# A change to a kernel

A Trainium2 kernel in raw Bass. Each change is traced through the code before it is run; then its result is given, and at the end why.

## The inputs

From the reference program:

~~~python
D_MODEL = 1024
BATCH = 1
SEQ = 512
DEPTH = 1
HEAD_DIM = 64
N_HEADS_SB = 8
N_HEADS_DSA = 8
N_HEADS_IDX = 8
D_IDX = 64
TOPK_MAX = 256
D_FF = 2816
Q_BLOCK = 128
N_MOD = 9
RMS_EPS = 1e-6
W_SB = N_HEADS_SB * HEAD_DIM
W_DSA = N_HEADS_DSA * HEAD_DIM
IN_SIZES = (W_SB, W_SB, W_SB,
            W_DSA, HEAD_DIM, HEAD_DIM,
            N_HEADS_IDX * D_IDX, D_IDX,
            N_HEADS_IDX)
D_IN = int(sum(IN_SIZES))
SPLIT_POINTS = tuple(int(v) for v in np.cumsum(IN_SIZES)[:-1])
kernel_name = "hybrid_stickbreaking_dsa_macaron_block"
_drawn_inputs = setup_inputs
def setup_inputs(seed: int = 0) -> dict:
    key = jax.random.key(seed)
    ks = jax.random.split(key, 24)
    f32 = jnp.float32
    def dense(k, shape, fan_in, mult=1.0):
        return jax.random.normal(k, shape, f32) * (mult * fan_in ** -0.5)
    def gain(k, shape):
        return 1.0 + 0.05 * jax.random.normal(k, shape, f32)
    L, D = DEPTH, D_MODEL
    return {
        "x": jax.random.normal(ks[0], (BATCH, SEQ, D), f32),
        "c": jax.random.normal(ks[1], (BATCH, D), f32),
        "w_ada": dense(ks[2], (L, D, N_MOD * D), D, 0.5),
        "b_ada": 0.02 * jax.random.normal(ks[3], (L, N_MOD * D), f32),
        "g_ffn1": gain(ks[4], (L, D)),
        "w1_ffn1": dense(ks[5], (L, D, D_FF), D),
        "w3_ffn1": dense(ks[6], (L, D, D_FF), D),
        "w2_ffn1": dense(ks[7], (L, D_FF, D), D_FF),
        "g_mix": gain(ks[8], (L, D)),
        "w_in": dense(ks[9], (L, D, D_IN), D),
        "g_q_dsa": gain(ks[10], (L, HEAD_DIM)),
        "g_k_dsa": gain(ks[11], (L, HEAD_DIM)),
        "w_proj_sb": dense(ks[12], (L, W_SB, D), W_SB),
        "w_proj_dsa": dense(ks[13], (L, W_DSA, D), W_DSA),
        "w_gate": dense(ks[14], (L, D, 2 * D), D),
        "b_gate": 0.02 * jax.random.normal(ks[15], (L, 2 * D), f32),
        "w_out": dense(ks[16], (L, D, D), D),
        "g_ffn2": gain(ks[17], (L, D)),
        "w1_ffn2": dense(ks[18], (L, D, D_FF), D),
        "w3_ffn2": dense(ks[19], (L, D, D_FF), D),
        "w2_ffn2": dense(ks[20], (L, D_FF, D), D_FF),
    }
def setup_inputs(seed=0):
    import zlib
    import numpy as np
    out = dict(_drawn_inputs(seed))
    spreads = {}
    factors = {'g_ffn1': 5.166,
     'g_mix': 2.901,
     'g_q_dsa': 8.0,
     'g_k_dsa': 8.0,
     'b_gate': 34.906,
     'g_ffn2': 7.79}
    for name, (base, spread) in spreads.items():
        noise = np.random.default_rng([zlib.crc32(name.encode()), seed]).standard_normal(out[name].shape)
        drawn = base * np.exp(spread * noise) if base else spread * noise
        out[name] = __import__('jax').numpy.asarray(drawn.astype(out[name].dtype))
    for name, factor in factors.items():
        out[name] = (out[name] * factor).astype(out[name].dtype)
    return out
~~~

## The kernel

This version passes the check below. Parts that the changes do not touch are left out, as marked.

~~~python
from contextlib import ExitStack
import concourse.bass as bass
from concourse import mybir
F32 = mybir.dt.float32
F32R = mybir.dt.float32r
BF16 = mybir.dt.bfloat16
ACT = mybir.ActivationFunctionType
ALU = mybir.AluOpType
AX = mybir.AxisListType
P = 128
D = 1024
S = 512
KD = D // P
NB = S // P
F = 2816
KF = F // P
HD = 64
NH = 8
TOPK = 128
EPS = 1e-6
UP_PAIRS = KF // 2
FFN_UNITS = 3 * UP_PAIRS
SLOT = 2112
# ... lines 24 to 27 left out
XC = HD + HD + HD + NH
U_X = FFN_UNITS
U_QD = U_X + 1
# ... lines 31 to 34 left out
U_GATE = U_VSB + 2
U_PROJ = U_GATE + 8
U_OUT = U_PROJ + 4
U_FFN2 = U_OUT + 4
U_END = U_FFN2 + FFN_UNITS
C_BADA, C_G, C_BGATE, C_C, C_GQ, C_GK, C_END = 0, 72, 96, 112, 120, 121, 122
HEAD_COLS = 2 * D
GROUPS = (9 * D - HEAD_COLS) // 512
LOOP_GROUPS = UP_PAIRS
REST = GROUPS - LOOP_GROUPS
SHIFT_MACS = 7
# ... lines 46 to 52 stand in the diff
S_OFF = {1: 0, 2: 256, 3: 640}
R_OFF = {0: 0, 1: 128, 2: 384, 3: 768}
ROUNDS = TOPK // 8
HALVES = ((slice(0, HD), slice(HD, P)), (slice(HD, P), slice(0, HD)))
# ... lines 57 to 63 stand in the diff
def tile_at(u, t):
    return before(u) + t + 1
def layer_kernel(nc, x, c, w_ada, b_ada, g_ffn1, w1_ffn1, w3_ffn1, w2_ffn1, g_mix, w_in, g_q_dsa, g_k_dsa,
                 w_proj_sb, w_proj_dsa, w_gate, b_gate, w_out, g_ffn2, w1_ffn2, w3_ffn2, w2_ffn2, out):
    ctx = ExitStack()
    with ctx:
# ... lines 70 to 83 left out
        n_hi = sb("n_hi", [P, KD, S], F32R)
        n_at = place[0]
        n_lo = sb("n_lo", [P, KD, S], F32R)
        nx = sb("nx", [P, KD, S], at=n_at)
        raw = [sb(f"raw{i}", [P, SLOT]) for i in range(2)]
        w_hi = [sb(f"w_hi{i}", [P, SLOT], F32R) for i in range(2)]
        w_lo = [sb(f"w_lo{i}", [P, SLOT], F32R) for i in range(2)]
# ... lines 91 to 98 left out
        share = sb("share", [P, P])
        rows = sb("rows", [C_END, P])
        cols = sb("cols", [P, C_END])
        mod = sb("mod", [P, 9 * KD])
        nscale = sb("nscale", [P, 3, KD])
        half_gate = sb("half_gate", [P, 2, KD])
        sc = sb("sc", [P, KD])
        eps = sb("eps", [P, 1])
# ... lines 107 to 119 left out
        nt = sb("nt", [P, 2, S])
        ssq = sb("ssq", [P, S])
# ... lines 122 to 124 left out
        mid_hi = sb("mid_hi", [P, KF, S], F32R)
        mid_lo = sb("mid_lo", [P, KF, S], F32R)
# ... lines 127 to 167 left out
        ps = ctx.enter_context(nc.psum_tensor("ps", [P, 8, S], F32))
# ... lines 169 to 186 left out
        mod_done = sem("mod_done")
        coef = sem("coef")
        raw_in = [sem(f"raw_in{i}") for i in range(2)]
        hi_done, lo_done = sem("hi_done"), sem("lo_done")
        tiles = sem("tiles")
        silu_done, mul_done = sem("silu_done"), sem("mul_done")
        mid_hi_done, mid_lo_done = sem("mid_hi_done"), sem("mid_lo_done")
        h_done = sem("h_done")
        sq_done, ssq_done = sem("sq_done"), sem("ssq_done")
        sum_done, std_done, rstd_done = sem("sum_done"), sem("std_done"), sem("rstd_done")
        nx_done, n_hi_done, n_lo_done = sem("nx_done"), sem("n_hi_done"), sem("n_lo_done")
# ... lines 198 to 219 left out
        gy_done, gz_done, mg_done, mg_hi_done, mg_lo_done = (
            sem(v) for v in ("gy_done", "gz_done", "mg_done", "mg_hi_done", "mg_lo_done"))
        h_t, out_copy = sem("h_t"), sem("out_copy")
        out_in = [sem(f"out_in{i}") for i in range(4)]
        def cols_unit(w, c0, n=256):
            return w[:, c0:c0 + n].rearrange("(k p) n -> p k n", p=P)
        def rows_unit(w, r0, c0, n):
            k = 2048 // n
            return w[r0:r0 + k * P, c0:c0 + n].rearrange("(k p) n -> p k n", p=P)
# ... lines 229 to 231 left out
        def middle_unit(u):
# ... lines 233 to 236 left out
            if u < U_KSB:
                return cols_unit(win, Q_SB + 256 * (u - U_QSB))
            if u < U_VSB:
                return cols_unit(win, K_SB + 256 * (u - U_KSB))
            if u < U_GATE:
                return rows_unit(win, 4 * P * (u - U_VSB), V_SB, 512)
            if u < U_PROJ:
                return cols_unit(wg, 256 * (u - U_GATE))
# ... lines 245 to 255 stand in the diff
            return KD * XC if u == U_X else 2048
        def in_parts(u):
            return 16 * 4 if u == U_X else 16
        def arrived(u):
            extra = in_parts(U_X) - 16 if u % 2 == U_X % 2 and u >= U_X else 0
# ... lines 261 to 263 left out
        def _(sp):
            def load(u, src, n):
                if u >= 2:
                    sp.wait_ge(lo_done, u - 1)
# ... lines 268 to 275 left out
            def ffn(f):
                w1, w3, w2 = ffn_w[f]
                u0 = (0, U_FFN2)[f]
# ... lines 279 to 287 left out
                with sp.Fori(1, UP_PAIRS) as i:
                    sp.wait_ge(lo_done, i * 2 + (u0 - 1))
                    sp.dma_start(raw_as(u0, 256), w1v[bass.ds(i, 1)].rearrange("a p k n -> (a p) k n")
                                 ).then_inc(raw_in[u0 % 2], 16)
                    sp.wait_ge(lo_done, i * 2 + u0)
                    sp.dma_start(raw_as(u0 + 1, 256), w3v[bass.ds(i, 1)].rearrange("a p k n -> (a p) k n")
                                 ).then_inc(raw_in[(u0 + 1) % 2], 16)
                w2v = w2.rearrange("(t k p) n -> t p k n", p=P, k=2)
                u1 = u0 + 2 * UP_PAIRS
                load(u1, w2v[0], 1024)
                with sp.Fori(0, (UP_PAIRS - 1) // 2) as i:
                    for r in range(2):
                        sp.wait_ge(lo_done, i * 2 + (u1 + r))
                        sp.dma_start(raw_as(u1 + 1 + r, 1024),
                                     w2v[bass.ds(i * 2 + (1 + r), 1)].rearrange("a p k n -> (a p) k n")
                                     ).then_inc(raw_in[(u1 + 1 + r) % 2], 16)
            ffn(0)
            sp.wait_ge(lo_done, U_X - 1)
            xr = raw[U_X % 2][:, 0:KD * XC].rearrange("p (k n) -> p k n", n=XC)
            for at, c0, c1 in ((0, K_D, K_D + HD), (HD, V_D, V_D + HD), (2 * HD, W_I, W_END),
                               (2 * HD + NH, K_I, K_I + HD)):
# ... lines 309 to 315 stand in the diff
                sp.dma_start(out_view[m], outb[:, o % 4]).then_inc(out_in[o % 4], 16)
            for i in range(4):
                sp.wait_ge(out_in[i], 16 * KD // 4)
        @block.gpsimd
        def _(pool):
# ... lines 321 to 327 left out
            g.memset(eps[:], EPS).then_inc(consts, 1)
            g.memset(share[:], 1.0 / D).then_inc(consts, 1)
# ... lines 330 to 343 left out
            def ada_load(gr, n, wait):
                if wait is not None:
# ... lines 346 to 349 left out
            pool.wait_ge(rstd_done, 1)
            for m in range(KD):
                pool.wait_ge(xg_done, m + 1)
                g.tensor_tensor(nx[:, m, :], nx[:, m, :], ssq[:], ALU.mult).then_inc(nx_done, 1)
            pool.wait_ge(shift_in[KD - 1], 16)
            for n in range(4):
                ada_load(0, n, 2 * n - 2 if n >= 2 else None)
# ... lines 357 to 374 stand in the diff
            g.affine_select(out=R[:, 0:P], in_=dist[:, 0:P], compare_op=ALU.is_ge, fill=NEG, base=0,
                            pattern=[[-1, P]], channel_multiplier=1).then_inc(consts, 1)
            for gr in range(LOOP_GROUPS, GROUPS):
                for n in range(4):
                    ada_load(gr, n, 8 * gr + 2 * n - 2)
            for n, i in enumerate((1, 2, 3)):
                pool.wait_ge(score_add, NH * (n + 1))
# ... lines 382 to 388 stand in the diff
            a.preload_act_table(ACT.Silu)
            dma_rows = [(C_G, 8, g_ffn1[0].rearrange("(r q) -> r q", q=P)),
# ... lines 391 to 398 left out
            def hi(u):
                act.wait_ge(raw_in[u % 2], arrived(u))
                if u >= 2:
                    act.wait_ge(tiles, before(u - 1))
                n = size(u)
                a.activation(w_hi[u % 2][:, 0:n], raw[u % 2][:, 0:n], ACT.Copy).then_inc(hi_done, 1)
            def hi_in_loop(i, u, signals):
# ... lines 406 to 425 stand in the diff
                with act.Fori(0, UP_PAIRS) as i:
                    hi_in_loop(i, u0 + 1, 4)
                    for t in range(2):
                        act.wait_ge(tiles, i * 4 + tile_at(u0, t))
                        act.wait_ge(mid_lo_done, i * 2 + (j0 + t + 1))
                        a.activation(nt[:, t, :], ps[:, t, :], ACT.Silu).then_inc(silu_done, 1)
# ... lines 432 to 436 left out
                    for t in range(2):
                        act.wait_ge(mul_done, i * 2 + (j0 + t + 3))
                        a.activation(mid_hi[:, bass.ds(i * 2 + t, 1), :], nt[:, t:t + 1, :], ACT.Copy).then_inc(mid_hi_done, 1)
# ... lines 440 to 444 left out
            a.activation(sc[:], cols[:, C_C:C_C + KD], ACT.Silu).then_inc(silu_c, 1)
            a.preload_act_table(ACT.Sqrt)
            for m in range(KD):
                act.wait_ge(x_t, m + 1)
                a.activation(h[:, m, :], ps[:, X_BANKS[m % 4], :], ACT.Copy).then_inc(h_done, 1)
# ... lines 450 to 456 stand in the diff
                a.activation(nx[:, m, :], h[:, m, :], ACT.Copy, scale=nscale[:, 0, m:m + 1]).then_inc(xg_done, 1)
            act.wait_ge(first_in, 16)
# ... lines 459 to 473 stand in the diff
                a.activation(sqt[:, y * P:(y + 1) * P].rearrange("p (b n) -> p b n", n=HD), src,
                             ACT.Square).then_inc(ksq_done, 1)
            hi(U_QD + 1)
            act.wait_ge(kss_done, 1)
            a.activation(kr[:], kr[:], ACT.Sqrt, bias=eps[:], scale=1.0 / HD).then_inc(kstd_done, 1)
            hi(U_QI)
            for j in range(NB):
                act.wait_ge(tiles, tile_at(U_QD + 1, j))
# ... lines 482 to 485 left out
                a.activation(sqt[:], ps[:, 4 + j, :], ACT.Square).then_inc(qsq_done, 1)
# ... lines 487 to 505 left out
            for t in range(8):
# ... lines 507 to 509 left out
                dst = (qsbT if t < 4 else ksbT)[:, t % 4, :]
# ... lines 511 to 575 left out
            hi(U_PROJ + 2)
            for m in range(KD):
                if m == 4:
                    hi(U_PROJ + 3)
                    hi(U_OUT)
# ... lines 581 to 598 stand in the diff
                if o >= 4:
                    act.wait_ge(out_in[o % 4], 16)
                a.activation(outb[:, o % 4], ps[:, m, :].rearrange("p (j q) -> p j q", q=P), ACT.Copy).then_inc(out_copy, 1)
        @block.vector
        def _(dve):
            v = nc.vector
            def lo(u):
                dve.wait_ge(hi_done, u + 1)
                n = size(u)
                v.tensor_tensor(w_lo[u % 2][:, 0:n], raw[u % 2][:, 0:n], w_hi[u % 2][:, 0:n].bitcast(F32),
                                ALU.subtract).then_inc(lo_done, 1)
            def lo_in_loop(i, u):
# ... lines 611 to 638 stand in the diff
            def ada_group(acc, arrive, mac_at, ks=range(KD)):
                for k in ks:
# ... lines 641 to 645 left out
                    else:
                        dve.wait_ge(ada_mac, mac_at + k)
                        v.scalar_tensor_tensor(out=acc, in0=w, scalar=sc[:, k:k + 1], in1=acc,
                                               op0=ALU.mult, op1=ALU.add).then_inc(ada_mac, 1)
            def ada_copy(bank, n, mm):
                dve.wait_ge(ada_mm, mm)
                v.tensor_copy(mod_rows[0:n, :], ps[0:n, bank, :]).then_inc(ada_rows, 1)
            def ada_columns(bank, n, m0, count):
                dve.wait_ge(ada_t, count)
# ... lines 655 to 664 stand in the diff
                j0 = KF * f
                if f == 0:
                    dve.wait_ge(consts, 14)
                with dve.Fori(0, UP_PAIRS) as i:
                    lo_in_loop(i, u0 + 1)
                    if f == 0:
# ... lines 671 to 675 left out
                        v.tensor_scalar(turns[:], turns[:], -1.0, None, ALU.add).then_inc(now_done, 1)
                    lo_in_loop(i, u0 + 2)
                    if f == 0:
                        ada_group(ada_acc[:], i * 32 + 16, i * 8, range(KD // 2, KD))
                        dve.wait_ge(acc_hi_done, i + 1)
                        v.tensor_tensor(acc_lo[:], ada_acc[:], acc_hi[:].bitcast(F32), ALU.subtract).then_inc(acc_lo_done, 1)
# ... lines 682 to 710 left out
            def head_macs(c0, arrive, ks, n):
                for k in ks:
                    dve.wait_ge(arrive[k], 16)
                    w, acc = slab[:, k, c0:c0 + D], head_acc[:, c0:c0 + D]
                    if k == 0:
                        v.tensor_scalar(acc, w, sc[:, 0:1], None, ALU.mult).then_inc(head_mac, 1)
                    else:
                        dve.wait_ge(head_mac, n + k)
                        v.scalar_tensor_tensor(out=acc, in0=w, scalar=sc[:, k:k + 1], in1=acc,
# ... lines 720 to 726 stand in the diff
            scale_of(0)
            head_macs(0, shift_in, range(SHIFT_MACS), KD)
            dve.wait_ge(first_hi, 1)
            v.tensor_tensor(w_lo[0][:, 0:1024], raw[0][:, 0:1024], w_hi[0][:, 0:1024].bitcast(F32),
                            ALU.subtract).then_inc(first_lo, 1)
            dve.wait_ge(hi_done, 1)
            v.tensor_tensor(w_lo[0][:, 1024:2048], raw[0][:, 1024:2048], w_hi[0][:, 1024:2048].bitcast(F32),
                            ALU.subtract).then_inc(lo_done, 1)
            dve.wait_ge(head_mm, 2)
            v.tensor_tensor(mod[:, 0:8], ps[:, 0, 0:8], cols[:, 0:8], ALU.add).then_inc(mod_done, 1)
            dve.wait_ge(mod_done, 2)
            for m in range(KD):
# ... lines 739 to 749 stand in the diff
            for y in range(2):
                dve.wait_ge(tiles, tile_at(U_X, y))
                dve.wait_ge(ksq_done, 1 + y)
                both = ps[:, 1 + y, 0:2 * XC].rearrange("p (b n) -> p b n", n=XC)
                for dup in range(2):
                    v.tensor_copy(ki[:, 2 * y:2 * y + 2, dup, :], both[:, :, 2 * HD + NH:XC]).then_inc(ki_tok, 1)
# ... lines 756 to 758 left out
            v.tensor_reduce(kr[:], sqt[:, 0:NB * HD].rearrange("p (b n) -> p b n", n=HD), AX.X, ALU.add).then_inc(kss_done, 1)
            dve.wait_ge(kstd_done, 1)
            v.reciprocal(kr[:], kr[:]).then_inc(kr_done, 1)
# ... lines 762 to 943 left out
            def merged(m):
# ... lines 945 to 947 left out
                v.tensor_tensor(g, g, ps[:, 4 + m % 4, :], ALU.mult).then_inc(gz_done, 1)
                dve.wait_ge(gz_done, m + 1)
                dve.wait_ge(gy_done, m + 1)
                v.tensor_tensor(g, g, gates[:, m, :], ALU.add).then_inc(mg_done, 1)
            def merged_lo(m):
                dve.wait_ge(mg_hi_done, m + 1)
                v.tensor_tensor(n_lo[:, m, :], gates[:, 8 + m, :], n_hi[:, m, :].bitcast(F32), ALU.subtract).then_inc(mg_lo_done, 1)
            for half in range(2):
                for m in range(4 * half, 4 * half + 4):
                    gated_sb(m)
                    if m == 1:
                        dve.wait_ge(yd_hi_done, 1)
                        v.tensor_tensor(yd_lo[:], ydT[:], yd_hi[:].bitcast(F32), ALU.subtract).then_inc(yd_lo_done, 1)
                    if m == 4 * half + 3:
                        lo(U_PROJ + 2 if half == 0 else U_OUT)
                for m in range(4 * half, 4 * half + 4):
                    merged(m)
                    if m > 4 * half:
# ... lines 966 to 986 stand in the diff
                return pe.matmul(dst, wlo, xhi, start=False, stop=last, skip_group_check=True)
            def column_tile(u, bank, t, act_hi, act_lo, width=256, nk=KD, step=None):
                for k in range(nk):
                    if step is not None:
                        pe.wait_ge(step[0], step[1] + k)
                    w = slice(k * width + t * P, k * width + (t + 1) * P)
                    ins = mm3(ps[:, bank, :], w_hi[u % 2][:, w], w_lo[u % 2][:, w], act_hi[:, k, :], act_lo[:, k, :],
                              k == 0, k == nk - 1)
                return ins
            def token_tile(u, dst, j, w0, n, width, ks, k0, first, last):
                for k in ks:
                    w = slice((k - k0) * width + w0, (k - k0) * width + w0 + n)
                    tok = slice(j * P, (j + 1) * P)
                    f, l = first and k == ks[0], last and k == ks[-1]
                    pe.matmul(dst, n_hi[:, k, tok], w_hi[u % 2][:, w], start=f, stop=False, skip_group_check=True)
# ... lines 1002 to 1015 stand in the diff
                    ins = pe.transpose(ps[:, bank, t * n:(t + 1) * n], mod_rows[0:n, t * P:(t + 1) * P], ident[0:n, 0:n])
                ins.then_inc(ada_t, 1)
# ... lines 1018 to 1040 stand in the diff
                        pe.matmul(ps[0:LOOP_GROUPS, 7, :], now[:], acc_hi[:], start=False, stop=False,
# ... lines 1042 to 1047 stand in the diff
                        if first and m == 0 and f == 0:
                            ada_turn(7, LOOP_GROUPS, 1)
                        if first and m == 7 and f == 0:
                            pe.wait_ge(mod_done, 3)
                        if first and m == 0:
                            pe.wait_ge(silu_done, j0 + KF + 2)
# ... lines 1054 to 1086 stand in the diff
            pe.wait_ge(consts, 14)
            pe.transpose(ps[:, 0, 0:C_END], rows[:], ident[0:C_END, 0:C_END]).then_inc(rows_t, 1)
            for j in range(NB):
                pe.wait_ge(x_in[j], 16)
            def add_x_square(m):
                pe.wait_ge(sq_done, m + 1)
                pe.matmul(ps[:, 4, :], share[:], nt[:, m % 2, :], start=m == 0, stop=m == KD - 1,
                          skip_group_check=True).then_inc(sum_done if m == KD - 1 else sq_used, 1)
            for m in range(KD):
                if m >= 4:
                    pe.wait_ge(h_done, m - 3)
                    pe.wait_ge(sq_done, m - 3)
# ... lines 1099 to 1105 left out
            for t in range(4):
                pe.matmul(ps[0:LOOP_GROUPS, 7, t * P:(t + 1) * P], zeros[:], ones[:], start=t == 0, stop=False,
                          skip_group_check=True)
# ... lines 1109 to 1114 left out
            for k in list(range(SHIFT_MACS, KD)) + [None]:
# ... lines 1116 to 1119 left out
                for t in range(KD):
                    w, r = ((head_acc[:, t * P:(t + 1) * P], ones[:, 0:1]) if k is None else
                            (slab[:, k, t * P:(t + 1) * P], sc[:, k:k + 1]))
                    ins = pe.matmul(ps[:, 0, t:t + 1], w, r, start=k == SHIFT_MACS and t == 0,
                                    stop=k is None and t == KD - 1, skip_group_check=True)
            ins.then_inc(head_mm, 1)
# ... lines 1126 to 1138 stand in the diff
                for j in range(NB):
                    ins = token_tile(u, ps[:, 4 + j, :], j, 0, 512, 512, range(4 * half, 4 * half + 4), 4 * half,
                                     half == 0, half == 1)
                    if half or j == NB - 1:
                        ins.then_inc(tiles, 1)
# ... lines 1144 to 1250 left out
            for hd in range(NH):
# ... lines 1252 to 1257 left out
                for b in range(NB):
                    ins = pe.matmul(psf[:, BLK[b]:BLK[b] + P], ident_bf[:], strict_bf[:], start=False, stop=False,
                                    skip_group_check=True)
# ... lines 1261 to 1291 left out
                for b in range(NB):
                    ins = pe.matmul(ps[half, B_Y, b * P:S], vsb[:, b, hd * HD:(hd + 1) * HD],
                                    sp_a[:, BLK[b]:BLK[b] + S - b * P], start=b == 0, stop=b == NB - 1,
                                    skip_group_check=True)
                ins.then_inc(pv_done, 1)
            sparse(32)
            for n in range(4):
# ... lines 1299 to 1301 left out
                pe.wait_ge(lo_done, u + 1)
                for t in range(4):
                    if n >= 2:
                        pe.wait_ge((gy_done, gz_done)[n % 2], t + 1)
                    column_tile(u, 4 * (n % 2) + t, t, *((ysb_hi, ysb_lo), (yd_hi, yd_lo))[n % 2], width=512,
                                nk=4, step=(ysb_lo_done, 1) if n == 0 else None).then_inc(tiles, 1)
                    if n == 0 and t == 0:
# ... lines 1309 to 1321 stand in the diff
def kernel(**inputs):
    import numpy as np
    import concourse.bacc as bacc
# ... lines 1325 to 1335 left out
~~~

## The check

Each version is built for the chip and then run in the instruction-level simulator with its race detector on. The run must end, and the outputs must be finite and agree with the reference within bounds. A version can fail by a data race, a semaphore race, a deadlock, NaN or inf, wrong values, a read of memory that it has not written, or a refusal by the build. The simulator fills memory that was never written with NaN and refuses most reads of bytes that still belong to an earlier tile. The race detector takes semaphore waits and drains, with what follows from them, as order. Queue order serves between TensorE's matmuls and transposes, except in the row-tile case below; on another engine it does not order a compute instruction's write after an earlier compute instruction's read, whatever the distance. It also counts as data races, when nothing orders them, two engines on one PSUM bank and 32-partition quadrant, reads included; two matmuls from different row tiles of one tiling mode into one bank and quadrant; and two Pool instructions in which different Q7 cores both read or both write the same 16 partitions, the cores being counted from each operand's start partition. A wait on an engine's compute instruction covers its earlier compute instructions. Most reads of SBUF or PSUM bytes last written under another tensor's name are refused, padding included.

## Change 1, to the kernel above

~~~diff
--- before.py
+++ after.py
@@ -46,7 +46,10 @@
 B_Z, B_Y, B_F, B_LG, B_PT, B_O = 0, 3, 4, 5, 6, 7
 X_BANKS = [2, 3, 5, 6]
 W2_ORDER = [4, 5, 6, 0, 1, 2, 3, 7]
-ORDERS = [list(range(KD)), W2_ORDER, list(range(KD)), W2_ORDER]
+HALF = S // 2
+H_BASE = [0, KD, 3 * KD, 5 * KD]
+N_BASE = [0, KD, 3 * KD]
+ADDED = KD - 3
 BLK = {0: 0, 1: 512, 3: 896, 2: 1024}
 ZW = 1280
 IDX = [(i, h) for i in (1, 2, 3) for h in range(NH)]
@@ -57,7 +60,9 @@
 def tiles_of(u):
     if u < U_X or u >= U_FFN2:
         n = u if u < U_X else u - U_FFN2
-        return 2 if n < 2 * UP_PAIRS else KD if n == FFN_UNITS - 1 else 1
+        return 2 if n < 2 * UP_PAIRS else 1 if n < FFN_UNITS - 1 else 2 * KD if u < U_X else KD
+    if U_OUT <= u:
+        return 2 * KD if u == U_FFN2 - 1 else 1
     return {U_X: 2, U_QD: 1, U_QD + 1: NB, U_VSB: 1, U_VSB + 1: NB}.get(u, 4 if U_PROJ <= u < U_OUT else 2)
 def before(u):
     return 1 + sum(tiles_of(v) for v in range(u))
@@ -245,11 +250,13 @@
             if u < U_OUT:
                 w = (w_proj_sb, w_proj_dsa)[(u - U_PROJ) % 2][0]
                 return rows_unit(w, 0, 512 * ((u - U_PROJ) // 2), 512)
-            return cols_unit(w_out[0], 256 * (u - U_OUT))
+            return rows_unit(w_out[0], 2 * P * (u - U_OUT), 0, D)
         def qi_parts(t):
             return [(2 * t + n, own, other) for n, (own, other) in enumerate(HALVES)]
         def qd2_heads(j, half, n):
             return qd2[j][half].rearrange("p (t two) q -> p two t q", two=2)[:, n]
+        def half_tokens(th):
+            return slice(th * HALF, (th + 1) * HALF)
         def raw_as(u, n):
             return raw[u % 2][:, 0:2048].rearrange("p (k n) -> p k n", n=n)
         def size(u):
@@ -309,7 +316,7 @@
                 sp.dma_start(xr[:, :, at:at + c1 - c0], cols_unit(win, c0, c1 - c0)).then_inc(raw_in[U_X % 2], 16)
             for u in range(U_QD, U_FFN2):
                 load(u, middle_unit(u), 512 if u in range(U_QD, U_QI) or u in range(U_VSB, U_GATE)
-                     or u in range(U_PROJ, U_OUT) else 256)
+                     or u in range(U_PROJ, U_OUT) else D if u >= U_OUT else 256)
             ffn(1)
             for o, m in enumerate(W2_ORDER):
                 sp.wait_ge(out_copy, o + 1)
@@ -357,18 +364,24 @@
             with pool.Fori(1, LOOP_GROUPS) as i:
                 for n in range(4):
                     ada_load(i, n, i * 8 + (2 * n - 2))
-            def add_squares(q):
-                for o in range(1, KD - 2):
-                    pool.wait_ge(sq_done, KD * q + o + 1)
+            def add_squares(q, th):
+                tok = half_tokens(th)
+                for o in range(1, ADDED + 1):
+                    pool.wait_ge(sq_done, N_BASE[q] + th * KD + o + 1)
                     if o >= 2:
-                        pool.wait_ge(ssq_done, (KD - 3) * (q - 1) + o - 1)
-                    g.tensor_tensor(ssq[:], ssq[:], nt[:, o % 2, :], ALU.add).then_inc(ssq_done, 1)
-            add_squares(1)
-            pool.wait_ge(hi_done, U_QD + 1)
-            pool.wait_ge(lo_done, U_QD)
-            g.tensor_tensor(w_lo[U_QD % 2][:, 0:2048], raw[U_QD % 2][:, 0:2048], w_hi[U_QD % 2][:, 0:2048].bitcast(F32),
-                            ALU.subtract).then_inc(lo_done, 1)
-            pool.wait_ge(n_lo_done, 2 * KD)
+                        pool.wait_ge(ssq_done, ADDED * (2 * (q - 1) + th) + o - 1)
+                    g.tensor_tensor(ssq[:, tok], ssq[:, tok], nt[:, o % 2, tok], ALU.add).then_inc(ssq_done, 1)
+            def pool_lo(u):
+                pool.wait_ge(hi_done, u + 1)
+                pool.wait_ge(lo_done, u)
+                n = size(u)
+                g.tensor_tensor(w_lo[u % 2][:, 0:n], raw[u % 2][:, 0:n], w_hi[u % 2][:, 0:n].bitcast(F32),
+                                ALU.subtract).then_inc(lo_done, 1)
+            add_squares(1, 0)
+            pool_lo(U_X)
+            add_squares(1, 1)
+            pool_lo(U_QD)
+            pool.wait_ge(n_lo_done, 3 * KD)
             g.iota(dist[:], pattern=[[1, S]], base=0, channel_multiplier=-1,
                    allow_small_or_imprecise_dtypes=True).then_inc(consts, 1)
             pool.wait_ge(consts, 15)
@@ -382,7 +395,9 @@
                 d = score[:, S_OFF[i] + i * P:S_OFF[i] + (i + 1) * P]
                 g.affine_select(out=d, in_=d, compare_op=ALU.is_ge, fill=NOT_CAUSAL, base=0,
                                 pattern=[[-1, P]], channel_multiplier=1).then_inc(causal, 1)
-            add_squares(2)
+            add_squares(2, 0)
+            pool_lo(U_FFN2)
+            add_squares(2, 1)
         @block.scalar
         def _(act):
             a = nc.scalar
@@ -406,20 +421,43 @@
                 act.wait_ge(raw_in[u % 2], i * 16 + arrived(u))
                 act.wait_ge(tiles, i * signals + before(u - 1))
                 a.activation(w_hi[u % 2][:, 0:2048], raw[u % 2][:, 0:2048], ACT.Copy).then_inc(hi_done, 1)
-            def squares(q, o):
-                act.wait_ge(h_done, KD * q + o + 1)
+            def square(q, th, o):
+                tok = half_tokens(th)
+                act.wait_ge(h_done, H_BASE[q] + th * KD + o + 1)
                 if o >= 3:
-                    act.wait_ge(ssq_done, (KD - 3) * (q - 1) + o - 2)
-                a.activation(ssq[:] if o == 0 else nt[:, o % 2, :], h[:, ORDERS[q][o], :], ACT.Square).then_inc(sq_done, 1)
-            def norm_std(q):
-                act.wait_ge(sum_done, q + 1)
-                a.activation(ssq[:], ps[:, 4, :], ACT.Sqrt, bias=eps[:]).then_inc(std_done, 1)
-            def norm_apply(q):
-                act.wait_ge(mod_done, q + 2)
+                    act.wait_ge(ssq_done, ADDED * (2 * (q - 1) + th) + o - 2)
+                dst = ssq[:, tok] if o == 0 else nt[:, o % 2, tok]
+                a.activation(dst, h[:, W2_ORDER[o], tok], ACT.Square).then_inc(sq_done, 1)
+            def norm_std(count, tok=slice(0, S)):
+                act.wait_ge(sum_done, count)
+                a.activation(ssq[:, tok], ps[:, 4, tok], ACT.Sqrt, bias=eps[:]).then_inc(std_done, 1)
+            def norm_hi(q, m, th=None):
+                if m == 0 and not th:
+                    act.wait_ge(mod_done, q + 2)
+                act.wait_ge(nx_done, N_BASE[q] + KD * (th or 0) + m + 1)
+                tok = slice(0, S) if th is None else half_tokens(th)
+                a.activation(n_hi[:, m, tok], nx[:, m, tok], ACT.Identity,
+                             bias=mod[:, 24 * q + m:24 * q + m + 1]).then_inc(n_hi_done, 1)
+            def norm(q, load_table):
+                for o in range(KD):
+                    square(q, 0, o)
+                for o in range(5):
+                    square(q, 1, o)
+                norm_std(2 * q, half_tokens(0))
+                square(q, 1, 5)
+                norm_hi(q, 0, 0)
+                norm_hi(q, 1, 0)
+                square(q, 1, 6)
+                square(q, 1, 7)
+                norm_hi(q, 2, 0)
+                norm_hi(q, 3, 0)
+                norm_std(2 * q + 1, half_tokens(1))
+                if load_table:
+                    a.preload_act_table(ACT.Silu)
+                for m in range(4, KD):
+                    norm_hi(q, m, 0)
                 for m in range(KD):
-                    act.wait_ge(nx_done, KD * q + m + 1)
-                    a.activation(n_hi[:, m, :], nx[:, m, :], ACT.Identity,
-                                 bias=mod[:, 24 * q + m:24 * q + m + 1]).then_inc(n_hi_done, 1)
+                    norm_hi(q, m, 1)
             def ffn(f):
                 u0 = (0, U_FFN2)[f]
                 j0 = KF * f
@@ -450,7 +488,7 @@
                 if m >= 2:
                     act.wait_ge(sq_used, m - 1)
                 a.activation(nt[:, m % 2, :], ps[:, X_BANKS[m % 4], :], ACT.Square).then_inc(sq_done, 1)
-            norm_std(0)
+            norm_std(1)
             a.preload_act_table(ACT.Silu)
             act.wait_ge(coef, 1)
             for m in range(KD):
@@ -459,15 +497,13 @@
             a.activation(w_hi[0][:, 0:1024], raw[0][:, 0:1024], ACT.Copy).then_inc(first_hi, 1)
             act.wait_ge(raw_in[0], 16)
             a.activation(w_hi[0][:, 1024:2048], raw[0][:, 1024:2048], ACT.Copy).then_inc(hi_done, 1)
-            norm_apply(0)
+            for m in range(KD):
+                norm_hi(0, m)
             ffn(0)
             hi(U_X)
             a.preload_act_table(ACT.Sqrt)
-            for o in range(KD):
-                squares(1, o)
-            norm_std(1)
+            norm(1, False)
             hi(U_QD)
-            norm_apply(1)
             for y in range(2):
                 act.wait_ge(tiles, tile_at(U_X, y))
                 src = ps[:, 1 + y, 0:2 * XC].rearrange("p (b n) -> p b n", n=XC)[:, :, 0:HD]
@@ -581,18 +617,10 @@
                 act.wait_ge(mg_done, m + 1)
                 a.activation(n_hi[:, m, :], gates[:, 8 + m, :], ACT.Copy).then_inc(mg_hi_done, 1)
             a.preload_act_table(ACT.Sqrt)
-            hi(U_OUT + 1)
-            for o in range(KD):
-                if o == 2:
-                    hi(U_OUT + 2)
-                if o == 4:
-                    hi(U_OUT + 3)
-                if o == 6:
-                    hi(U_FFN2)
-                squares(2, o)
-            norm_std(2)
-            a.preload_act_table(ACT.Silu)
-            norm_apply(2)
+            for n in range(1, 4):
+                hi(U_OUT + n)
+            hi(U_FFN2)
+            norm(2, True)
             ffn(1)
             for o, m in enumerate(W2_ORDER):
                 act.wait_ge(h_t, o + 1)
@@ -611,28 +639,46 @@
                 dve.wait_ge(hi_done, i * 2 + (u + 1))
                 v.tensor_tensor(w_lo[u % 2][:, 0:2048], raw[u % 2][:, 0:2048], w_hi[u % 2][:, 0:2048].bitcast(F32),
                                 ALU.subtract).then_inc(lo_done, 1)
-            def norm_rstd(q):
-                dve.wait_ge(std_done, q + 1)
-                v.reciprocal(ssq[:], ssq[:]).then_inc(rstd_done, 1)
-            def norm_x(q, m):
+            def norm_rstd(count, tok=slice(0, S)):
+                dve.wait_ge(std_done, count)
+                v.reciprocal(ssq[:, tok], ssq[:, tok]).then_inc(rstd_done, 1)
+            def norm_x(q, m, th):
+                tok = half_tokens(th)
                 if m == 0:
-                    dve.wait_ge(rstd_done, q + 1)
+                    dve.wait_ge(rstd_done, 2 * q + th)
                     dve.wait_ge(coef, (1, 3, 5)[q])
-                v.scalar_tensor_tensor(out=nx[:, m, :], in0=h[:, m, :], scalar=nscale[:, q, m:m + 1], in1=ssq[:],
+                v.scalar_tensor_tensor(out=nx[:, m, tok], in0=h[:, m, tok], scalar=nscale[:, q, m:m + 1], in1=ssq[:, tok],
                                        op0=ALU.mult, op1=ALU.mult).then_inc(nx_done, 1)
-            def norm_lo(q, m):
-                dve.wait_ge(n_hi_done, KD * q + m + 1)
-                v.scalar_tensor_tensor(out=n_lo[:, m, :], in0=nx[:, m, :], scalar=mod[:, 24 * q + m:24 * q + m + 1],
-                                       in1=n_hi[:, m, :].bitcast(F32), op0=ALU.add, op1=ALU.subtract).then_inc(n_lo_done, 1)
-            def norm_apply(q):
-                norm_x(q, 0)
-                norm_x(q, 1)
-                norm_lo(q, 0)
-                norm_x(q, 2)
-                for m in range(1, KD):
+            def norm_lo(q, m, th=None):
+                dve.wait_ge(n_hi_done, N_BASE[q] + KD * (th or 0) + m + 1)
+                tok = slice(0, S) if th is None else half_tokens(th)
+                v.scalar_tensor_tensor(out=n_lo[:, m, tok], in0=nx[:, m, tok], scalar=mod[:, 24 * q + m:24 * q + m + 1],
+                                       in1=n_hi[:, m, tok].bitcast(F32), op0=ALU.add, op1=ALU.subtract).then_inc(n_lo_done, 1)
+            def norm(q, gate):
+                for o in range(KD):
+                    residual(q, o, gate, 0)
+                for o in range(6):
+                    residual(q, o, gate, 1)
+                norm_rstd(2 * q, half_tokens(0))
+                norm_x(q, 0, 0)
+                norm_x(q, 1, 0)
+                residual(q, 6, gate, 1)
+                residual(q, 7, gate, 1)
+                norm_lo(q, 0, 0)
+                for m in range(1, 4):
+                    norm_x(q, m + 1, 0)
+                    norm_lo(q, m, 0)
+                norm_rstd(2 * q + 1, half_tokens(1))
+                for m in range(4, KD):
+                    if m + 1 < KD:
+                        norm_x(q, m + 1, 0)
+                    norm_lo(q, m, 0)
+                norm_x(q, 0, 1)
+                norm_x(q, 1, 1)
+                for m in range(KD):
                     if m + 2 < KD:
-                        norm_x(q, m + 2)
-                    norm_lo(q, m)
+                        norm_x(q, m + 2, 1)
+                    norm_lo(q, m, 1)
             def scale_of(q):
                 v.scalar_tensor_tensor(out=nscale[:, q, :], in0=mod[:, 24 * q + 8:24 * q + 16], scalar=1.0,
                                        in1=cols[:, C_G + 8 * q:C_G + 8 * q + 8], op0=ALU.add, op1=ALU.mult).then_inc(coef, 1)
@@ -655,10 +701,11 @@
                 v.tensor_tensor(mod[:, m0:m0 + 4 * n].rearrange("p (g t) -> p t g", t=4),
                                 ps[:, bank, 0:4 * n].rearrange("p (t g) -> p t g", g=n),
                                 cols[:, m0:m0 + 4 * n].rearrange("p (g t) -> p t g", t=4), ALU.add).then_inc(mod_done, 1)
-            def residual(q, o, bank, gate):
-                m = ORDERS[q][o]
-                dve.wait_ge(tiles, tile_at((U_X - 1, U_OUT, U_END - 1)[q - 1], o))
-                v.scalar_tensor_tensor(out=h[:, m, :], in0=ps[:, bank, :], scalar=gate[:, m:m + 1], in1=h[:, m, :],
+            def residual(q, o, gate, th=None):
+                m = W2_ORDER[o]
+                tok = slice(0, S) if th is None else half_tokens(th)
+                dve.wait_ge(tiles, tile_at((U_X - 1, U_FFN2 - 1, U_END - 1)[q - 1], KD * (th or 0) + o))
+                v.scalar_tensor_tensor(out=h[:, m, tok], in0=ps[:, m, tok], scalar=gate[:, m:m + 1], in1=h[:, m, tok],
                                        op0=ALU.mult, op1=ALU.add).then_inc(h_done, 1)
             def ffn(f):
                 u0 = (0, U_FFN2)[f]
@@ -720,7 +767,7 @@
                                                op0=ALU.mult, op1=ALU.add).then_inc(head_mac, 1)
             dve.wait_ge(silu_c, 1)
             head_macs(D, scale_in, range(KD), 0)
-            norm_rstd(0)
+            norm_rstd(1)
             dve.wait_ge(head_mm, 1)
             v.tensor_tensor(mod[:, 8:16], ps[:, 1, 8:16], cols[:, 8:16], ALU.add).then_inc(mod_done, 1)
             dve.wait_ge(mod_done, 1)
@@ -739,11 +786,7 @@
                 norm_lo(0, m)
             ffn(0)
             dve.wait_ge(coef, 2)
-            for o in range(KD):
-                residual(1, o, W2_ORDER[o], half_gate[:, 0, :])
-            lo(U_X)
-            norm_rstd(1)
-            norm_apply(1)
+            norm(1, half_gate[:, 0, :])
             def rest_group(g, ks=range(KD)):
                 gr = LOOP_GROUPS + g
                 ada_group(ada_rest[:, g, :], 32 * gr + 16, 8 * gr, ks)
@@ -966,21 +1009,16 @@
                         merged_lo(m - 1)
                 merged_lo(4 * half + 3)
                 lo(U_PROJ + 3 if half == 0 else U_OUT + 1)
-            for o in range(KD):
-                if o == 2:
-                    lo(U_OUT + 2)
-                if o == 4:
-                    lo(U_OUT + 3)
-                if o == 6:
-                    lo(U_FFN2)
-                residual(2, o, o, mod[:, 40:48])
-            norm_rstd(2)
-            norm_apply(2)
+            lo(U_OUT + 2)
+            lo(U_OUT + 3)
+            norm(2, mod[:, 40:48])
+            dve.wait_ge(lo_done, U_FFN2 + 1)
             ffn(1)
             for o in range(KD):
-                residual(3, o, W2_ORDER[o], half_gate[:, 1, :])
+                residual(3, o, half_gate[:, 1, :])
         @block.tensor
         def _(pe):
+            ALL = [slice(0, S)]
             def mm3(dst, whi, wlo, xhi, xlo, first, last):
                 pe.matmul(dst, whi, xhi, start=first, stop=False, skip_group_check=True)
                 pe.matmul(dst, whi, xlo, start=False, stop=False, skip_group_check=True)
@@ -1002,14 +1040,34 @@
                     pe.matmul(dst, n_hi[:, k, tok], w_lo[u % 2][:, w], start=False, stop=False, skip_group_check=True)
                     ins = pe.matmul(dst, n_lo[:, k, tok], w_hi[u % 2][:, w], start=False, stop=l, skip_group_check=True)
                 return ins
-            def norm_sum(q):
-                pe.wait_ge(ssq_done, (KD - 3) * q)
-                pe.wait_ge(h_done, KD * q + ORDERS[q].index(4) + 1)
-                pe.matmul(ps[:, 4, :], share[:], ssq[:], start=True, stop=False)
-                pe.wait_ge(sq_done, KD * (q + 1) - 1)
-                pe.matmul(ps[:, 4, :], share[:], nt[:, KD % 2, :], start=False, stop=False)
-                pe.wait_ge(sq_done, KD * (q + 1))
-                pe.matmul(ps[:, 4, :], share[:], nt[:, (KD - 1) % 2, :], start=False, stop=True).then_inc(sum_done, 1)
+            def norm_sum(q, th):
+                tok = half_tokens(th)
+                pe.wait_ge(ssq_done, ADDED * (2 * (q - 1) + th + 1))
+                if th == 0:
+                    pe.wait_ge(h_done, H_BASE[q] + KD + 1)
+                else:
+                    pe.wait_ge(std_done, 2 * q)
+                pe.matmul(ps[:, 4, tok], share[:], ssq[:, tok], start=th == 0, stop=False, skip_group_check=True)
+                pe.wait_ge(sq_done, N_BASE[q] + KD * (th + 1) - 1)
+                pe.matmul(ps[:, 4, tok], share[:], nt[:, KD % 2, tok], start=False, stop=False, skip_group_check=True)
+                pe.wait_ge(sq_done, N_BASE[q] + KD * (th + 1))
+                pe.matmul(ps[:, 4, tok], share[:], nt[:, (KD - 1) % 2, tok], start=False, stop=True,
+                          skip_group_check=True).then_inc(sum_done, 1)
+            def row_tile(u, m, k, k_in, act_hi, act_lo, tok, first, last):
+                w = slice(k * D + m * P, k * D + (m + 1) * P)
+                return mm3(ps[:, m, tok], w_hi[u % 2][:, w], w_lo[u % 2][:, w], act_hi[:, k_in, tok], act_lo[:, k_in, tok],
+                           first, last)
+            def by_halves(u, q, k0, act_hi, act_lo):
+                for th in range(2):
+                    for o, m in enumerate(W2_ORDER):
+                        if th:
+                            pe.wait_ge(h_done, H_BASE[q] + o + 1)
+                        for k in range(2):
+                            ins = row_tile(u, m, k, k0 + k, act_hi, act_lo, half_tokens(th), False, k == 1)
+                        ins.then_inc(tiles, 1)
+                        if th == 1 and o == 3:
+                            norm_sum(q, 0)
+                norm_sum(q, 1)
             def ada_turn(bank, n, count):
                 pe.wait_ge(ada_rows, count)
                 for t in range(4):
@@ -1018,23 +1076,25 @@
             def ffn(f):
                 u0 = (0, U_FFN2)[f]
                 j0 = KF * f
-                with pe.Fori(0, UP_PAIRS) as i:
-                    for r in range(2):
-                        u = u0 + r
-                        pe.wait_ge(lo_done, i * 2 + (u + 1))
-                        pe.wait_ge((silu_done, mul_done)[r], i * 2 + (j0 + 2))
-                        if r == 0:
-                            for k in range(KD):
-                                pe.wait_ge(n_lo_done, KD * 2 * f + k + 1)
-                                for t in range(2):
-                                    w = slice(k * 256 + t * P, k * 256 + (t + 1) * P)
-                                    ins = mm3(ps[:, t, :], w_hi[u % 2][:, w], w_lo[u % 2][:, w], n_hi[:, k, :],
-                                              n_lo[:, k, :], k == 0, k == KD - 1)
-                                    if k == KD - 1:
-                                        ins.then_inc(tiles, 1)
-                        else:
+                def w1_unit(i, tokens):
+                    pe.wait_ge(lo_done, i * 2 + (u0 + 1))
+                    pe.wait_ge(silu_done, i * 2 + (j0 + 2))
+                    for th, tok in enumerate(tokens):
+                        for k in range(KD):
+                            if tokens is not ALL or f == 0:
+                                pe.wait_ge(n_lo_done, N_BASE[2 * f] + KD * th + k + 1)
                             for t in range(2):
-                                column_tile(u, 2 + t, t, n_hi, n_lo).then_inc(tiles, 1)
+                                w = slice(k * 256 + t * P, k * 256 + (t + 1) * P)
+                                ins = mm3(ps[:, t, tok], w_hi[u0 % 2][:, w], w_lo[u0 % 2][:, w], n_hi[:, k, tok],
+                                          n_lo[:, k, tok], k == 0 and th == 0, k == KD - 1)
+                                if k == KD - 1 and th == len(tokens) - 1:
+                                    ins.then_inc(tiles, 1)
+                def w3_unit(i):
+                    u = u0 + 1
+                    pe.wait_ge(lo_done, i * 2 + (u + 1))
+                    pe.wait_ge(mul_done, i * 2 + (j0 + 2))
+                    for t in range(2):
+                        column_tile(u, 2 + t, t, n_hi, n_lo).then_inc(tiles, 1)
                     if f == 0:
                         pe.wait_ge(acc_lo_done, i + 1)
                         pe.wait_ge(now_done, i * 2 + 2)
@@ -1042,6 +1102,11 @@
                                   skip_group_check=True)
                         pe.matmul(ps[0:LOOP_GROUPS, 7, :], now[:], acc_lo[:], start=False, stop=False,
                                   skip_group_check=True).then_inc(ada_mm, 1)
+                w1_unit(0, ALL if f == 0 else [half_tokens(0), half_tokens(1)])
+                with pe.Fori(0, UP_PAIRS - 1) as i:
+                    w3_unit(i)
+                    w1_unit(i + 1, ALL)
+                w3_unit(UP_PAIRS - 1)
                 u1 = u0 + 2 * UP_PAIRS
                 def down(u, k_at, first=False, last=False):
                     for o, m in enumerate(W2_ORDER):
@@ -1054,33 +1119,32 @@
                         if first and m == 2:
                             pe.wait_ge(mul_done, j0 + KF + 2)
                         for k in range(2):
-                            w = slice(k * D + m * P, k * D + (m + 1) * P)
-                            ins = mm3(ps[:, m, :], w_hi[u % 2][:, w], w_lo[u % 2][:, w], mid_hi[:, k_at(k), :],
-                                      mid_lo[:, k_at(k), :], first and k == 0, last and k == 1)
+                            ins = row_tile(u, m, k, k_at(k), mid_hi, mid_lo, slice(0, S), first and k == 0, last and k == 1)
                         if last or m == W2_ORDER[-1]:
                             ins.then_inc(tiles, 1)
                         if last and f == 1 and o >= 2:
                             out_tile(o - 2)
                 def out_tile(o):
                     m = W2_ORDER[o]
-                    pe.wait_ge(h_done, KD * 3 + o + 1)
+                    pe.wait_ge(h_done, H_BASE[3] + o + 1)
                     for j in range(NB):
                         ins = pe.transpose(ps[:, m, j * P:(j + 1) * P], h[:, m, j * P:(j + 1) * P], ident[:])
                     ins.then_inc(h_t, 1)
                 pe.wait_ge(lo_done, u1 + 1)
                 pe.wait_ge(mid_lo_done, j0 + 2 + 2)
-                down(u1, lambda k: slice(k, k + 1), first=True)
+                down(u1, lambda k: k, first=True)
                 pe.wait_ge(mid_lo_done, j0 + KF + 2)
                 with pe.Fori(0, (UP_PAIRS - 3) // 2) as i:
                     for r in range(2):
                         pe.wait_ge(lo_done, i * 2 + (u1 + 2 + r))
                         down(u1 + 1 + r, lambda k: bass.ds(i * 4 + (2 + 2 * r + k), 1))
-                for n in (UP_PAIRS - 2, UP_PAIRS - 1):
-                    pe.wait_ge(lo_done, u1 + n + 1)
-                    down(u1 + n, lambda k: slice(2 * n + k, 2 * n + k + 1), last=n == UP_PAIRS - 1)
+                pe.wait_ge(lo_done, u1 + UP_PAIRS - 1)
+                down(u1 + UP_PAIRS - 2, lambda k: 2 * UP_PAIRS - 4 + k)
+                pe.wait_ge(lo_done, u1 + UP_PAIRS)
                 if f == 0:
-                    norm_sum(1)
+                    by_halves(u1 + UP_PAIRS - 1, 1, KF - 2, mid_hi, mid_lo)
                 else:
+                    down(u1 + UP_PAIRS - 1, lambda k: KF - 2 + k, last=True)
                     out_tile(KD - 2)
                     out_tile(KD - 1)
             pe.wait_ge(rows_in, 16 * 8)
@@ -1126,13 +1190,13 @@
             ffn(0)
             u = U_X
             pe.wait_ge(lo_done, u + 1)
-            for k in range(KD):
-                pe.wait_ge(n_lo_done, KD + k + 1)
-                for j in range(NB):
-                    ins = token_tile(u, ps[:, 1 + j // 2, (j % 2) * XC:(j % 2 + 1) * XC], j, 0, XC, XC, [k], 0,
-                                     k == 0 and j % 2 == 0, k == KD - 1)
-                    if k == KD - 1 and j % 2:
-                        ins.then_inc(tiles, 1)
+            for th in range(2):
+                for k in range(KD):
+                    pe.wait_ge(n_lo_done, N_BASE[1] + KD * th + k + 1)
+                    for j in (2 * th, 2 * th + 1):
+                        ins = token_tile(u, ps[:, 1 + th, (j % 2) * XC:(j % 2 + 1) * XC], j, 0, XC, XC, [k], 0,
+                                         k == 0 and j % 2 == 0, k == KD - 1)
+                ins.then_inc(tiles, 1)
             for half in range(2):
                 u = U_QD + half
                 pe.wait_ge(lo_done, u + 1)
@@ -1309,13 +1373,20 @@
                         sparse(33)
                     if n == 0 and t == 1:
                         yd_turn(3, 16)
-            for m in range(KD):
-                u = U_OUT + m // 2
+            for n in range(3):
+                u = U_OUT + n
                 pe.wait_ge(lo_done, u + 1)
-                if m == 0:
-                    pe.wait_ge(mg_done, KD)
-                column_tile(u, m, m % 2, n_hi, n_lo, step=(mg_lo_done, 1) if m == 0 else None).then_inc(tiles, 1)
-            norm_sum(2)
+                for m in range(KD):
+                    if n == 0:
+                        pe.wait_ge(gy_done if m < 4 else gz_done, m + 5 if m < 4 else m + 1)
+                    for k in range(2):
+                        if m == 0:
+                            pe.wait_ge(mg_lo_done, 2 * n + k + 1)
+                        ins = row_tile(u, m, k, 2 * n + k, n_hi, n_lo, slice(0, S), n == 0 and k == 0, False)
+                ins.then_inc(tiles, 1)
+            pe.wait_ge(lo_done, U_FFN2)
+            pe.wait_ge(mg_lo_done, KD)
+            by_halves(U_FFN2 - 1, 2, KD - 2, n_hi, n_lo)
             ffn(1)
 _INS = ["x", "c", "w_ada", "b_ada", "g_ffn1", "w1_ffn1", "w3_ffn1", "w2_ffn1", "g_mix", "w_in", "g_q_dsa", "g_k_dsa",
         "w_proj_sb", "w_proj_dsa", "w_gate", "b_gate", "w_out", "g_ffn2", "w1_ffn2", "w3_ffn2", "w2_ffn2"]
~~~

### Trace

1. The hunks, in order.
- Constants: `HALF`=256, `H_BASE`=[0,8,24,40], `N_BASE`=[0,8,24], `ADDED`=5; `ORDERS` removed.
- `tiles_of`: unit 32 and unit `U_FFN2-1` signal 16; the other `U_OUT` units signal 1.
- `middle_unit`, SP `load`: `w_out` in row units of width 1024.
- Pool: `add_squares` per half; `pool_lo` for `U_X`, `U_QD`, `U_FFN2` (`w_lo`, `lo_done`); iota waits `n_lo_done` 24.
- ACT: `square`, `norm_std`, `norm_hi` interleaved per half (`ssq`, `nt`, bank 4, `n_hi`); `hi` calls moved.
- DVE: `norm`, `residual` per half (`h`, `nx`, `n_lo`, banks 0-7); `lo(U_X)` and `lo(U_FFN2)` removed.
- PE: `norm_sum`, `row_tile`, `by_halves`; first `w1_unit` peeled; `U_X` per half (banks 1, 2); output projection accumulated in banks 0-7.

2. Counts. `h_done`: 8 from the x copies, +16, +16, so 8, 24, 40 = `H_BASE`. `sq_done`, `nx_done`, `n_hi_done`, `n_lo_done`: 8, then 24 = `N_BASE`. `sum_done`, `std_done`, `rstd_done`: 1, then 2 and 3, then 4 and 5, matching `2*q+th`. `ssq_done` reaches 5, 10, 15, 20. `before(32)` = 1+44+10 = 55. `by_halves` signals 56..71, and `residual(1,o,th)` waits 56+8·th+o. The `U_OUT` units 0-2 each have one `ins.then_inc(tiles, 1)`, the fourth has 16. All agree with `tiles_of`.

3. Do PE and DVE meet on a bank in `by_halves`? The Trainium skill, "PSUM — Partial Sum Buffer", states that two engines collide on one bank and quadrant even at disjoint columns. DVE reads bank 4, half 0, after `tiles` 56. PE writes half 1 of bank 4 only after `pe.wait_ge(h_done, H_BASE[q] + o + 1)` = 9, the increment of that read. For o=3 (bank 0) the wait is 12, for o=7 (bank 7) it is 16. DVE's half-1 read waits for tile 64+o. Each bank alternates between the engines under waits.

4. Bank 4 in `norm_sum`. For th=0 the wait `h_done` 17 is the half-1 residual of o=0, DVE's last read of bank 4. ACT reads it after `sum_done` 2. For th=1 PE waits `std_done` 2, and ACT reads again after `sum_done` 3. Values: `start=th == 0` clears the bits over the whole bank, no matmul touches columns 256..511 afterwards, so the first th=1 matmul overwrites, as the same skill page states. The stale partial sums are not added.

5. Cycle, q=1? PE stops after th=1, o=3 for `ssq_done` 5 and `sq_done` 15, 16. These need only half-0 residuals (`h_done` up to 16) and `add_squares(1, 0)`. `square(1,1,3)` needs `ssq_done` 6, behind `pool_lo(U_X)`, which needs `hi_done` 34 and `lo_done` 33. `hi(U_X)` precedes `norm` on ACT and waits `tiles` 55. `square(1,1,4)` needs tile 68, issued after `norm_sum(1,0)`, which is free by then. DVE does six half-1 residuals, `norm_rstd(2)`, `norm_x` 0 and 1, residuals 6 and 7. ACT meanwhile runs `norm_std(2)`, square 5, `norm_hi` 0 and 1 (`nx_done` 9, 10), squares 6 and 7, `norm_hi` 2 and 3 (11, 12). DVE issues `norm_x(m+1)` before `norm_lo(m)`, so both arrive. `norm_std(3)` needs `ssq_done` 10 and `sq_done` 24, both produced earlier. `norm_hi(4,0)` needs `nx_done` 13, issued before `norm_rstd(3)`. No wait depends on a later one.

6. `nt` and `ssq`. th=1, o=3 rewrites `nt[:,1,tok]` after `ssq_done` 6 (add o=1); o=6 waits 9 (add o=4); o=7 waits 10. Pool's add o waits `sq_done` 16+o+1 and its own previous add. `norm_std` overwrites `ssq` after `sum_done`, which covers PE's read. The following Silu into `nt` waits on `tiles`, later on PE than `norm_sum`. All Pool operands start at partition 0, so each Q7 core stays on its own 16 partitions.

7. `nx` sits on `n_lo` (`at=n_at`). For q=2, PE still reads `n_lo[:, 6:8, 256:512]` in th=1, o=6..7 while DVE writes `nx[:, m, 0:256]`. Is that an overlap? The columns are disjoint, and the half-1 bytes still carry the name `n_lo` from `merged_lo`. Half 0 is rewritten after `rstd_done` 4, which follows `sum_done` 4 and thus PE's th=0 matmuls. Half 1 is rewritten after `rstd_done` 5, behind all of `by_halves`. `n_hi` follows through `nx_done`. DVE's reads of its own `h` are ordered by the chain `h_done`, `sq_done`, `sum_done`, `std_done`, `rstd_done`.

8. `lo_done` from two engines. `pool_lo(33)` waits 33, then gives 34; `pool_lo(34)` waits 34. `pool_lo(U_FFN2)` waits for DVE's `lo(U_OUT + 3)`, and `dve.wait_ge(lo_done, U_FFN2 + 1)` holds DVE's next increment behind it. The overwrite of `w_lo` is covered by `hi`'s wait on `before(u - 1)`. The lines that order DVE's `lo(U_QD+1)` after the Pool increment are left out.

9. `U_X` unit. Bank 1 is written after `n_lo_done` 9; `norm_lo(1,0,0)` comes after `residual(q, 7, gate, 1)` on DVE, and a wait covers earlier instructions, so DVE's reads of banks 1 and 2 are done. th=1 waits 17..24. `U_QD` writes bank 4 after those waits, which follow `std_done` 3. `hi(U_QD)` overwrites `w_hi[0]` after `tiles` 71.

10. Output projection. `rows_unit(w_out, 256n, 0, 1024)` gives k=2, rows 2n and 2n+1 in blocks of 128, matching `k_in = 2*n+k` and `k0`=6. The removed `mg_done` wait is replaced per bank: bank 0 waits `gy_done` 5, bank 3 waits 8, bank 4 `gz_done` 5, bank 7 `gz_done` 8; `merged(m)` reads `ps[:, 4 + m % 4, :]` and increments `gz_done`. The body of `gated_sb` is left out. `mg_lo_done` waits run 1,2 / 3,4 / 5,6 / 8. Order of supply: `hi(U_OUT+2)` needs unit `U_OUT`, `hi(U_OUT+3)` unit `U_OUT+1`, `hi(U_FFN2)` unit `U_OUT+2`; each needs only `lo` calls placed before `norm(2)` on DVE. The chain advances.

11. Peeled `w1_unit`, f=1. Waits `n_lo_done` 25..32, then 33..40. Banks 0 and 1 get `start` only at k=0, th=0; th=1, k=0 finds cleared bits and overwrites. `n_lo_done` 25 covers all sixteen residual reads. `tiles` is signalled twice, at th=1, k=7. The sequence w1(0), w3(0), w1(1) … w1(10), w3(10) gives eleven pairs with the `lo_done` waits u0+1+2i and u0+2+2i.

12. Operands. Pool touches SBUF only; matmul outputs are 256 or 512 columns inside one bank; no new memory is allocated. `down` with an integer k gives a [128, 512] moving operand. `out_tile` waits 41..48, matching `residual(3, …)`.

13. Weighing. No printed line leads to a race, a cycle or a wrong sum. The riskiest new access is PE writing half 1 of a bank whose half 0 DVE reads, closed by `pe.wait_ge(h_done, H_BASE[q] + o + 1)`; next is bank 4, closed by `pe.wait_ge(std_done, 2 * q)`. The remaining risk lies in counts inside the omitted lines. The version is expected to pass.

Verdict before the run: it passes the check (chance of passing: 82 in 100).

### Result

The version passed the check.

## Why change 1 passed

A near version failed with a data race:

~~~text
PsumBankConflict: PSUM bank conflict (core 0): PE WRITE(ps) and the earlier DVE READ(ps) both use PSUM bank 4, partitions 0-31, and nothing orders them: the earlier instruction is DVE instruction #246 and engine PE is only synchronized with DVE instructions through #245.
[cut]
~~~

From that version to this one:

~~~diff
--- before.py
+++ after.py
@@ -1046,4 +1046,6 @@
                 if th == 0:
                     pe.wait_ge(h_done, H_BASE[q] + KD + 1)
+                else:
+                    pe.wait_ge(std_done, 2 * q)
                 pe.matmul(ps[:, 4, tok], share[:], ssq[:, tok], start=th == 0, stop=False, skip_group_check=True)
                 pe.wait_ge(sq_done, N_BASE[q] + KD * (th + 1) - 1)
@@ -1059,4 +1061,6 @@
                 for th in range(2):
                     for o, m in enumerate(W2_ORDER):
+                        if th:
+                            pe.wait_ge(h_done, H_BASE[q] + o + 1)
                         for k in range(2):
                             ins = row_tile(u, m, k, k0 + k, act_hi, act_lo, half_tokens(th), False, k == 1)
~~~

The most fragile place is `by_halves`. It finishes the last unit for tokens 0..255 in all eight banks and then returns to the same banks for tokens 256..511, while DVE's `residual` reads the first half. The columns are disjoint, but the Trainium skill, "PSUM — Partial Sum Buffer", states that two engines on one bank and quadrant collide even at disjoint columns, and the check counts that as a race.

The line that keeps it right is `pe.wait_ge(h_done, H_BASE[q] + o + 1)` under `if th:`. For q=1 it waits for 9 up to 16, each value being the increment of the half-0 `residual` on bank `W2_ORDER[o]`.

The near version lacks this wait. It also lacks `pe.wait_ge(std_done, 2 * q)` in `norm_sum`, but that one orders PE after ACT's read of bank 4, and the message names a DVE read. `W2_ORDER[0]` is 4, so its first second-half write goes to bank 4, directly after tile 63, with nothing tying it to DVE's read released by tile 56. The message fits: a PE write against a DVE read in bank 4, with PE synchronized through #245 and the read at #246. It does not name the source lines; #246 is likely the half-0 `residual` with q=1, o=0. By the skill page such a collision on the chip gives wrong reads; neither version's behaviour on a chip was run.

The trace in hindsight. Step 3 decided it: it asked whether PE and DVE meet on a bank in `by_halves` and closed the question with the `h_done` wait (9, 12 and 16 for banks 4, 0 and 7), the line whose absence fits the near version's message. Step 12 is inexact: the `U_X` matmuls write `XC` = 200 columns, not 256 or 512, though still inside one bank. Step 8 rested on left-out lines for the order of DVE's `lo(U_QD+1)` after the Pool increment, and step 10 on the left-out body of `gated_sb`. The pass settles both doubts for the simulator's check.

To carry over. When a matmul accumulation is split into column halves of the same PSUM banks and another engine reads the first half early, check that each second-half write is ordered after that bank's read, for instance by a wait on the increment of that read or of a later compute instruction of that engine. Disjoint columns within one bank and quadrant do not separate two engines.
